# A change to a kernel

A Trainium2 kernel in Tile. Each change is traced through the code before it is run; then its result is given, and at the end why.

## The inputs

From the reference program:

~~~python
D_MODEL = 2048
BATCH = 1
SEQ = 256
DEPTH = 2
N_A = DEPTH // 2
N_B = DEPTH - N_A
POOL_WINDOWS = (2, 4, 8, 16)
N_POOL_GROUPS = len(POOL_WINDOWS)
POOL_GROUP = D_MODEL // N_POOL_GROUPS
N_DIFF_HEADS = D_MODEL // 256
DIFF_HEAD_DIM = D_MODEL // N_DIFF_HEADS // 2
V_HEAD_DIM = 2 * DIFF_HEAD_DIM
ROT_DIM = DIFF_HEAD_DIM // 4
ROPE_THETA = 500000.0
Q_BLOCK = 128
D_FF = -(-8 * D_MODEL // (3 * 256)) * 256
EPS = 1e-6
kernel_name = "yoco_pool_diffattn_hybrid"
_drawn_inputs = setup_inputs
def setup_inputs(seed: int = 0) -> dict:
    key = jax.random.key(seed)
    ks = jax.random.split(key, 20)
    f32 = jnp.float32
    D = D_MODEL
    def gain(k, shape):
        return 1.0 + 0.05 * jax.random.normal(k, shape, f32)
    return {
        "x": jax.random.normal(ks[0], (BATCH, SEQ, D), f32),
        "norm_mix_pre": gain(ks[1], (DEPTH, D)),
        "norm_mix_post": gain(ks[2], (DEPTH, D)),
        "norm_ffn_pre": gain(ks[3], (DEPTH, D)),
        "norm_ffn_post": gain(ks[4], (DEPTH, D)),
        "w_pool": jax.random.normal(ks[5], (N_A, N_POOL_GROUPS, POOL_GROUP, POOL_GROUP), f32) * POOL_GROUP ** -0.5,
        "pool_scale": 1.0 + 0.1 * jax.random.normal(ks[6], (N_A, D), f32),
        "kv_norm": gain(ks[7], (D,)),
        "w_kv": jax.random.normal(ks[8], (D, 2 * D), f32) * D ** -0.5,
        "w_q": jax.random.normal(ks[9], (N_B, D, D), f32) * D ** -0.5,
        "lambda_q1": 0.1 * jax.random.normal(ks[10], (N_B, DIFF_HEAD_DIM), f32),
        "lambda_k1": 0.1 * jax.random.normal(ks[11], (N_B, DIFF_HEAD_DIM), f32),
        "lambda_q2": 0.1 * jax.random.normal(ks[12], (N_B, DIFF_HEAD_DIM), f32),
        "lambda_k2": 0.1 * jax.random.normal(ks[13], (N_B, DIFF_HEAD_DIM), f32),
        "subln_gain": gain(ks[14], (N_B, V_HEAD_DIM)),
        "w_o": jax.random.normal(ks[15], (N_B, D, D), f32) * D ** -0.5,
        "w_ffn_gate": jax.random.normal(ks[16], (DEPTH, D, D_FF), f32) * D ** -0.5,
        "w_ffn_up": jax.random.normal(ks[17], (DEPTH, D, D_FF), f32) * D ** -0.5,
        "w_ffn_down": jax.random.normal(ks[18], (DEPTH, D_FF, D), f32) * D_FF ** -0.5,
    }
def setup_inputs(seed=0):
    import zlib
    import numpy as np
    out = dict(_drawn_inputs(seed))
    spreads = {}
    factors = {}
    for name, (base, spread) in spreads.items():
        noise = np.random.default_rng([zlib.crc32(name.encode()), seed]).standard_normal(out[name].shape)
        drawn = base * np.exp(spread * noise) if base else spread * noise
        out[name] = __import__('jax').numpy.asarray(drawn.astype(out[name].dtype))
    for name, factor in factors.items():
        out[name] = (out[name] * factor).astype(out[name].dtype)
    return out
~~~

## The kernel

This version passes the check below. Parts that the changes do not touch are left out, as marked.

~~~python
import math
from contextlib import ExitStack
import numpy as np
import concourse.bass as bass
import concourse.tile as tile
from concourse import mybir
from concourse.masks import make_identity
from concourse._compat import with_exitstack
F32 = mybir.dt.float32
F32R = mybir.dt.float32r
I32 = mybir.dt.int32
AF = mybir.ActivationFunctionType
ALU = mybir.AluOpType
AX = mybir.AxisListType
PSUM = bass.MemoryType.PSUM
P = 128
D = 2048
S = 256
NT = D // P
DFF = 5632
FT = DFF // P
NH = 8
HD = 128
VD = 256
ROT = 32
CB = 512
KC = 2
AHEAD = 3
RAWS = 11
LEAD = 8
QT = 4
SETS = 4
SLOTS = 68
def seven(i):
    return True
HASTE = 200
WINDOWS = (2, 4, 8, 16)
EPS = 1e-6
SPAN = 144
LAMBDA_INIT = 0.8 - 0.6 * math.exp(-0.3 * 1)
SCALE = HD ** -0.5
MASKED = -1e30
LAM = 5 * NT + 2
NCOL = LAM + 4
RSQRT_SEED = float(0x5F3759DF)
@with_exitstack
def yoco_kernel(ctx: ExitStack, tc: tile.TileContext, ins, out):
    nc = tc.nc
    const = ctx.enter_context(tc.tile_pool(name="const", bufs=1))
    hlp = ctx.enter_context(tc.tile_pool(name="hlp", bufs=SLOTS))
    wp = ctx.enter_context(tc.tile_pool(name="wp", bufs=3))
    tmp = ctx.enter_context(tc.tile_pool(name="tmp", bufs=2))
    tiny = ctx.enter_context(tc.tile_pool(name="tiny", bufs=2))
    dram = ctx.enter_context(tc.tile_pool(name="dram", bufs=1, space=bass.MemoryType.DRAM))
    psm = ctx.enter_context(tc.tile_pool(name="psm", bufs=6, space=PSUM))
    pss = ctx.enter_context(tc.tile_pool(name="pss", bufs=2, space=PSUM))
    count = [0]
    def uid(s):
        count[0] += 1
        return f"{s}_{count[0]}"
    def slot(dtype=F32):
        return hlp.tile([P, 512], dtype, tag="hl", name=uid("hl"))
    def bank():
        return psm.tile([P, 512], F32, tag="mm", name=uid("mm"))
    def side():
        return pss.tile([P, 512], F32, tag="ms", name=uid("ms"))
    def half(tag="h", bufs=4):
        return tmp.tile([P, 256], F32, tag=tag, name=uid(tag), bufs=bufs)
    def small(n, tag, dtype=F32, bufs=2):
        return tiny.tile([P, n], dtype, tag=tag, name=uid(tag), bufs=bufs)
    xrow = [[slot() for _ in range(4)] for _ in range(2)]
    x_in = ins["x"][0]
    for c in range(4):
        for tb in range(2):
            nc.sync.dma_start(xrow[tb][c], x_in[tb * P:(tb + 1) * P, c * CB:(c + 1) * CB])
    band = []
    for i in range(2):
        band.append(slot()[:, :2 * (SPAN + 16)].rearrange("p (g u) -> p g u", g=2))
        nc.sync.dma_start(band[i], ins["band"][:, 2 * i:2 * i + 2, :])
    cols = const.tile([P, NCOL], F32, name="cols")
    nc.gpsimd.dma_start(cols, ins["cols"])
    ident = const.tile([P, P], F32, name="ident")
    make_identity(nc, ident)
    ones = const.tile([P, P], F32, name="ones")
    nc.gpsimd.memset(ones, 1.0)
    eps = const.tile([P, 1], F32, name="eps")
    nc.vector.memset(eps, EPS)
    mask = const.tile([P, 2 * P], F32, name="mask")
# ... lines 89 to 95 left out
    def piece(w, r, c0):
        pieces.append(w[r:r + KC * P, c0:c0 + CB].rearrange("(kt p) n -> p kt n", p=P))
        return len(pieces) - 1
    def plan_block(w, rows, c0):
        for r in range(0, rows, KC * P):
            plan.append(("split", piece(w, r, c0)))
    def plan_plain(w0, c0, w1, c1):
        for r in range(0, D, KC * P):
            for w, c in ((w0, c0), (w1, c1)):
                plan.append(("split", piece(w, r, c)))
    def plan_seven(w, c0, c1):
# ... lines 107 to 109 left out
        def at(r0, c):
            return [piece(w, r0 + i * KC * P, c) for i in range(n)]
# ... lines 112 to 118 left out
        t1 = [("t1", key, i) for i in range(n)]
        early = [("sum", t1[i], b11[i], b12[i], True, False) for i in range(n)]
        early += [("sum", b12[i], b12[i], b22[i], False, False) for i in range(n)]
        place = len(plan)
# ... lines 123 to 142 left out
    LEFT = (FT - 4 * SETS) // KC
    ORDER = []
# ... lines 145 to 174 left out
    PAIRS = (DFF // CB - 1) // 2
    def plan_ffn(l):
        w_g, w_u = ins["w_ffn_gate"][l], ins["w_ffn_up"][l]
        plan_plain(w_g, 2 * PAIRS * CB, w_u, 2 * PAIRS * CB)
        for i in range(PAIRS):
            for n, w in enumerate((w_g, w_u)):
                if seven(2 * i + n):
                    plan_seven(w, 2 * i * CB, (2 * i + 1) * CB)
                else:
                    plan_plain(w, 2 * i * CB, w, (2 * i + 1) * CB)
        plan_down(ins["w_ffn_down"][l])
# ... lines 186 to 205 left out
    ready = []
# ... lines 207 to 209 left out
    def load_weights(upto):
        while loaded[0] < min(upto, len(by_turn)):
            i = by_turn[loaded[0]]
            raw = wp.tile([P, KC, CB], F32, tag="wr", name=uid("wr"), bufs=RAWS)
            nc.sync.dma_start(raw, pieces[i])
            raws[i] = raw
            loaded[0] += 1
    gate = [None, None]
    def behind(i, ins):
        if gate[i] is not None:
            tc.add_manual_dep(
                ins.ins, gate[i].ins.name,
                mybir.DependencyInfo(mybir.DependencyClass.NoSync, mybir.DependencyReason.DATA), reason="queue")
    def taken(i):
        uses[i] -= 1
        got = raws[i]
        if not uses[i]:
            del raws[i]
        return got
    def stage_weights(upto):
        while len(ready) < upto and staged[0] < len(plan):
            op = plan[staged[0]]
            staged[0] += 1
            for i in (op[1:2] if op[0] == "split" else op[2:4]):
                if isinstance(i, int):
                    load_weights(turns_of[i] + 1)
            if op[0] == "sum":
                _, to, a, b, new, by_dma = op
                if new:
                    raws[to] = wp.tile([P, KC, CB], F32, tag="wr", name=uid("wr"), bufs=RAWS)
                dst, x0, x1 = taken(to), taken(a), taken(b)
                if by_dma:
                    nc.gpsimd.dma_start(dst, x0 if b == to else x1, accum_op=ALU.add)
                else:
                    behind(1, nc.vector.tensor_tensor(out=dst, in0=x0, in1=x1, op=ALU.add))
            else:
                src = taken(op[1])
                wh = wp.tile([P, KC, CB], F32R, tag="wh", name=uid("wh"), bufs=AHEAD + 1)
                wl = wp.tile([P, KC, CB], F32R, tag="wl", name=uid("wl"), bufs=AHEAD + 1)
                behind(0, nc.scalar.copy(wh, src))
                behind(1, nc.vector.tensor_tensor(out=wl, in0=src, in1=wh.bitcast(F32), op=ALU.subtract))
                ready.append((wh, wl))
            load_weights(loaded_for(staged[0]))
    seen = [0]
    met = [0]
    def loaded_for(step):
        while met[0] < step:
            op = plan[met[0]]
            met[0] += 1
            for i in (op[1:2] if op[0] == "split" else op[2:4]):
                if isinstance(i, int):
                    seen[0] = max(seen[0], turns_of[i] + 1)
        return seen[0] + LEAD
    used = [0]
    def take_weights():
        i = used[0]
        used[0] += 1
        got = ready[i]
        ready[i] = None
        return got
    def next_weights():
        stage_weights(used[0] + 1 + AHEAD)
        return take_weights()
    later = []
    def nothing():
        pass
    def run_later(n=1):
        for _ in range(min(n, len(later))):
            later.pop(0)()
    def parts(xs, k, tb):
        if isinstance(xs[k], tuple):
            c = (k % 2) * S + tb * P
            return xs[k][0][:, c:c + P], xs[k][1][:, c:c + P]
        return xs[k][:, tb * P:(tb + 1) * P], xs[k][:, S + tb * P:S + (tb + 1) * P]
    def triple(ps, x, w, j, first, last):
        nc.tensor.matmul(ps, x[0], w[0][:, j, :], start=first, stop=False, skip_group_check=True)
        nc.tensor.matmul(ps, x[0], w[1][:, j, :], start=False, stop=False, skip_group_check=True)
        nc.tensor.matmul(ps, x[1], w[0][:, j, :], start=False, stop=last, skip_group_check=True)
    def group_plain(xs, feed=None, pace=lambda k0: 1, ahead=None):
        ps = [[bank() for _ in range(2)] for _ in range(2)]
        def product(tb, c, k0, w):
            for j in range(KC):
                k = k0 + j
                triple(ps[tb][c], parts(xs, k, tb), w, j, k == 0, k == NT - 1)
# ... lines 294 to 310 left out
        for k0 in range(k1, NT, KC):
# ... lines 312 to 318 left out
        return [[lambda tb=tb, c=c: ps[tb][c] for c in range(2)] for tb in range(2)]
    def group_seven(xs, mix, pace=1):
        x, y = bank(), bank()
        z = v = None
        def product(ps, side_of, first, n=QT):
            for k0 in range(0, n, KC):
                w = next_weights()
                for j in range(KC):
                    triple(ps, side_of(k0 + j), w, j, first and k0 + j == 0, False)
                run_later(pace)
        def keep(ps):
            s = slot()
            with tc.high_priority(offset=HASTE):
                nc.scalar.copy(s, ps)
            return s
        def of(name):
            hi, lo = mix[name]
            return lambda k: (hi[:, k * P:(k + 1) * P], lo[:, k * P:(k + 1) * P])
        product(x, lambda k: parts(xs, k, 0), True)
        u1 = keep(x)
        product(y, lambda k: parts(xs, QT + k, 0), True)
        product(x, of("s2"), False)
        u2 = keep(x)
        z = bank()
        product(z, of("s1"), True)
        d = slot()
        with tc.high_priority(offset=HASTE):
            nc.vector.tensor_tensor(out=d, in0=z, in1=u2, op=ALU.subtract)
        product(x, of("s3"), False)
        u3 = keep(x)
        v = bank()
        product(v, of("s4"), True)
        product(x, lambda k: parts(xs, QT + k, 1), False)
        ps = [[y, v], [x, z]]
        for k0 in range(2 * QT, NT, KC):
            for c in range(2):
                w = next_weights()
                for tb in range(2):
                    for j in range(KC):
                        k = k0 + j
                        triple(ps[tb][c], parts(xs, k, tb), w, j, False, k == NT - 1)
                run_later(pace)
        def sum_of(ps, other, op):
            def get():
                s = slot()
                with tc.high_priority(offset=HASTE):
                    nc.vector.tensor_tensor(out=s, in0=ps, in1=other, op=op)
                return s
            return get
        return [
            [sum_of(y, u1, ALU.add), sum_of(v, d, ALU.add)],
            [lambda: x, sum_of(z, u3, ALU.subtract)],
        ]
    def block_r(xs, done, feed=None, tail=0, ps=None, k_from=0, pace=1):
        fresh = ps is None
        if fresh:
            ps = [bank() for _ in range(2)]
        end = len(xs) - 1
        def product(tb, k0, w):
            for j in range(KC):
                k = k0 + j
                triple(ps[tb], parts(xs, k, tb), w, j, fresh and k == 0, k == end)
        tail *= KC
        for k0 in range(k_from, len(xs) - tail, KC):
            if feed is not None:
                feed(k0)
            w = next_weights()
            for tb in range(2):
                product(tb, k0, w)
            run_later(pace)
        if tail:
            k1 = len(xs) - tail
            ws = []
            stage_weights(used[0] + AHEAD + 1)
            for k0 in range(k1, len(xs), KC):
                if feed is not None:
                    feed(k0)
                ws.append(take_weights())
                product(0, k0, ws[-1])
            done(0, ps[0])
            for i, w in enumerate(ws):
                product(1, k1 + i * KC, w)
                if i + 1 < len(ws):
                    stage_weights(used[0] + i + 1)
            done(1, ps[1])
        else:
            for tb in range(2):
                done(tb, ps[tb])
    def split(dst, src, gain):
        hi, lo = dst[:, :S], dst[:, S:]
        if gain is None:
            i0 = nc.scalar.copy(hi, src)
            i1 = nc.vector.tensor_tensor(out=lo, in0=src, in1=hi.bitcast(F32), op=ALU.subtract)
        else:
            i0 = nc.scalar.mul(hi, src, gain)
            i1 = nc.vector.scalar_tensor_tensor(
                out=lo, in0=src, scalar=gain, in1=hi.bitcast(F32), op0=ALU.mult, op1=ALU.subtract)
        return i0, i1
    def rsqrt(src, scale, base=None, first=False):
        n = src.shape[1]
        a = small(n, "rs_a")
        if base is None:
            nc.vector.tensor_scalar(out=a, in0=src, scalar1=scale, scalar2=EPS, op0=ALU.mult, op1=ALU.add)
        else:
            nc.vector.scalar_tensor_tensor(out=a, in0=src, scalar=scale, in1=base, op0=ALU.mult, op1=ALU.add)
        sd = small(n, "rs_sd")
        i0 = nc.scalar.activation(sd, src, AF.Sqrt, bias=eps if base is None else base, scale=scale)
        y = small(n, "rs_y")
        nc.vector.reciprocal(y, sd)
# ... lines 428 to 430 left out
        nc.vector.scalar_tensor_tensor(out=u, in0=y2, scalar=-0.5, in1=a, op0=ALU.mult, op1=ALU.mult)
        r = small(n, "rs_r", bufs=8)
        i1 = nc.vector.scalar_tensor_tensor(out=r, in0=u, scalar=1.5, in1=y, op0=ALU.add, op1=ALU.mult)
        if first:
            gate[:] = [i0, i1]
        return r
    def gain_at(c0):
        return lambda k: cols[:, c0 + k:c0 + k + 1]
    mix_pre = [gain_at(0), gain_at(NT)]
    ffn_pre = [gain_at(2 * NT), gain_at(3 * NT)]
    kv_gain = gain_at(4 * NT)
    lam_p = small(2, "lam_p")
    for i in range(2):
        nc.vector.tensor_tensor(
            out=lam_p[:, i:i + 1], in0=cols[:, LAM + 2 * i:LAM + 2 * i + 1],
            in1=cols[:, LAM + 2 * i + 1:LAM + 2 * i + 2], op=ALU.mult)
    ps = side()
    nc.tensor.matmul(ps[:, 0:2], ones, lam_p, start=True, stop=True)
    lam_e = small(2, "lam_e")
    nc.scalar.activation(lam_e, ps[:, 0:2], AF.Exp)
    neg_lam = const.tile([P, 1], F32, name="neg_lam")
    nc.vector.tensor_tensor(out=neg_lam, in0=lam_e[:, 1:2], in1=lam_e[:, 0:1], op=ALU.subtract)
    nc.vector.tensor_scalar(out=neg_lam, in0=neg_lam, scalar1=-LAMBDA_INIT, scalar2=None, op0=ALU.add)
    nc.scalar.activation(small(2, "warm"), lam_e, AF.Sqrt)
    subln = const.tile([P, 2], F32, name="subln")
    nc.vector.tensor_scalar(out=subln, in0=cols[:, 5 * NT:5 * NT + 2], scalar1=1.0 - LAMBDA_INIT, scalar2=None, op0=ALU.mult)
    def on_rows(v):
        rows = [None] * 4
        def load(c):
            if rows[c] is None:
                rows[c] = slot()
            nc.sync.dma_start(rows[c], v[c * CB:(c + 1) * CB].partition_broadcast(P))
        return rows, [lambda c=c: load(c) for c in range(4)]
    def mean_rsqrt(ss, first=False):
        ms = small(1, "ms")
        nc.vector.tensor_reduce(out=ms, in_=ss, axis=AX.X, op=ALU.add)
        return rsqrt(ms, 1.0 / D, None, first)
    def square(src, total):
        nc.scalar.activation(slot(), src, AF.Square, accum_out=total)
    def sums():
        return [small(4, "ss", bufs=4) for _ in range(2)]
    ss = sums()
    for c in range(4):
        square(xrow[0][c], ss[0][:, c:c + 1])
        nc.vector.scalar_tensor_tensor(
            out=slot(), in0=xrow[1][c], scalar=1.0, in1=xrow[1][c], op0=ALU.mult, op1=ALU.mult,
            accum_out=ss[1][:, c:c + 1])
    r = [mean_rsqrt(ss[tb], True) for tb in range(2)]
    bs0, bs1 = [], []
    for i in range(2):
# ... lines 481 to 492 left out
    stage_weights(1)
    scale_rows, loads = on_rows(ins["pool_scale"][0])
    post_rows, more = on_rows(ins["norm_mix_post"][0])
    for i in range(4):
        scale_rows[i], post_rows[i] = slot(), slot()
    loads[0]()
    more[0]()
    xs = [slot(F32R) for _ in range(NT)]
    def windows(k):
        g = k // 4
        ps = side()
        sl = slice((k % 4) * P, (k % 4 + 1) * P)
        nc.tensor.matmul(
            ps[:, :SPAN], xrow[0][g][:, sl], bs0[g], start=True, stop=False, skip_group_check=True)
        nc.tensor.matmul(
            ps[:, P:S], xrow[1][g][:, sl], bs1[g], start=False, stop=True, skip_group_check=True)
        ins = split(xs[k], ps[:, :S], mix_pre[0](k))
        if k == 1:
            gate[:] = ins
    def add(m, r, tb, c, sl=slice(0, CB)):
        return nc.vector.scalar_tensor_tensor(
            out=xrow[tb][c][:, sl], in0=m[tb][c][:, sl], scalar=r[tb],
            in1=xrow[tb][c][:, sl], op0=ALU.mult, op1=ALU.add)
    def residual(m, r, rest, gain, keep=None, full=None):
        xs = [slot(F32R) for _ in range(NT)]
        done = [0]
        def ahead(tb):
            if tb:
                for sl in (slice(0, 256), slice(256, 512)):
                    add(m, r, 1, 0, sl)
            ps = side()
            at = slice(tb * P, (tb + 1) * P)
            for k in range(4):
                nc.tensor.transpose(
                    out=ps[:, k * P:(k + 1) * P], in_=xrow[tb][0][:, k * P:(k + 1) * P], identity=ident)
            for k in range(4):
                hi, lo = xs[k][:, at], xs[k][:, S + tb * P:S + (tb + 1) * P]
                src = ps[:, k * P:(k + 1) * P]
                i0 = nc.scalar.mul(hi, src, gain(k))
                i1 = nc.vector.scalar_tensor_tensor(
                    out=lo, in0=src, scalar=gain(k), in1=hi.bitcast(F32), op0=ALU.mult, op1=ALU.subtract)
                if k == 1:
                    gate[:] = [i0, i1]
            if keep is not None:
                for i in range(2):
                    nc.vector.tensor_copy(
                        keep[i].rearrange("p (j t) -> p j t", j=2)[:, :, at],
                        ps[:, i * S:(i + 1) * S].rearrange("p (j t) -> p j t", j=2))
            for i in range(2 if full is not None else 0):
                if not tb:
                    full.append(slot())
                for j in range(2):
                    nc.scalar.mul(
                        full[i][:, j * S + tb * P:j * S + (tb + 1) * P],
                        ps[:, (2 * i + j) * P:(2 * i + j + 1) * P], gain(2 * i + j))
            if tb:
                behind(1, add(m, r, 0, 1))
                add(m, r, 1, 1)
                done[0] = 2
        def turn(i):
            ps = side()
            for j in range(2):
                k = 2 * i + j
                for tb in range(2):
                    nc.tensor.transpose(
                        out=ps[:, j * S + tb * P:j * S + (tb + 1) * P],
                        in_=xrow[tb][k // 4][:, (k % 4) * P:(k % 4 + 1) * P], identity=ident)
            for j in range(2):
                ins = split(xs[2 * i + j], ps[:, j * S:(j + 1) * S], gain(2 * i + j))
            if i == 0:
                gate[:] = ins
            if keep is not None:
                nc.vector.tensor_copy(keep[i], ps)
            if full is not None and i < QT:
                full.append(slot())
                for j in range(2):
                    nc.scalar.mul(full[i][:, j * S:(j + 1) * S], ps[:, j * S:(j + 1) * S], gain(2 * i + j))
        def feed(k0):
            while done[0] < min(NT // 2, k0 // 2 + 2):
                i = done[0]
                if i == 0:
                    add(m, r, 1, 0, slice(0, 128))
                    add(m, r, 1, 0, slice(128, 256))
                elif i == 1:
                    add(m, r, 1, 0, slice(256, 512))
                if i in (1, 3, 5):
                    c = (i + 1) // 2
                    behind(1, add(m, r, 0, c))
                    add(m, r, 1, c)
                turn(i)
                if i in (1, 2, 3) and rest:
                    behind(1, rest.pop(0)())
                done[0] += 1
        ss2 = sums()
        r_col = []
        def squares(c):
            for tb in range(2):
                square(xrow[tb][c], ss2[tb][:, c:c + 1])
        later[:0] = [nothing, nothing] + [f for c in range(4) for f in (lambda c=c: squares(c), nothing)] + [
            lambda: r_col.extend(mean_rsqrt(ss2[tb]) for tb in range(2)),
        ]
        return xs, feed, r_col, ahead
    def project(blocks, gain_rows, scale_rows=None, feed=None, tail=2, ready=None, sets=None, pool=False):
        m = [[None] * 4 for _ in range(2)]
        ss = sums()
        r = [None, None]
        base = [None, None]
        rest = []
        def finish(c, tb, ps):
            m[tb][c] = slot()
            src = ps
            if scale_rows is not None:
                src = m[tb][c]
                nc.vector.tensor_tensor(out=src, in0=ps, in1=scale_rows[c], op=ALU.mult)
            square(src, ss[tb][:, c:c + 1])
            if c == 2:
                base[tb] = small(1, "base")
                nc.vector.tensor_reduce(out=base[tb], in_=ss[tb][:, :3], axis=AX.X, op=ALU.add)
                nc.vector.tensor_scalar(
                    out=base[tb], in0=base[tb], scalar1=1.0 / D, scalar2=EPS, op0=ALU.mult, op1=ALU.add)
                nc.scalar.activation(small(1, "warm"), base[tb], AF.Sqrt)
            if c == 3:
                r[tb] = rsqrt(ss[tb][:, 3:], 1.0 / D, base[tb], True)
                rest.append(lambda: nc.vector.tensor_tensor(out=m[tb][c], in0=src, in1=gain_rows[c], op=ALU.mult))
                if ready is not None:
                    ready(tb, m, r, rest)
                elif tb == 0:
                    add(m, r, 0, 0)
            else:
                nc.vector.tensor_tensor(out=m[tb][c], in0=src, in1=gain_rows[c], op=ALU.mult)
        if pool:
            for c in range(2):
                block_r(blocks[c], lambda tb, ps: finish(c, tb, ps), lambda k0: feed(c, k0))
            ps = [[bank() for _ in range(2)] for _ in range(2)]
            stage_weights(used[0] + AHEAD + 1)
            ws = []
            def product(tb, c, k0, w):
                xs = blocks[c]
                for j in range(KC):
                    k = k0 + j
                    triple(ps[tb][c - 2], parts(xs, k, tb), w, j, k == 0, k == len(xs) - 1)
            for tb in range(2):
                for c in (2, 3):
                    for k0 in range(0, len(blocks[c]), KC):
                        if tb == 0:
                            feed(c, k0)
                            ws.append(take_weights())
                            product(tb, c, k0, ws[-1])
                        else:
                            product(tb, c, k0, ws.pop(0))
                            if ws:
                                stage_weights(used[0] + 4 - len(ws))
                    finish(c, tb, ps[tb][c - 2])
            return m, r, rest
        if sets is None:
            for c in range(4):
                block_r(blocks[c], lambda tb, ps: finish(c, tb, ps), feed and (lambda k0: feed(c, k0)),
                        tail if c == 3 else 0)
            return m, r, rest
        hs, side_of, loads, midway = sets
        for c in (0, 2):
            loads[c]()
            banks = {}
            def at(name):
                fresh = name not in banks
                if fresh:
                    banks[name] = side() if name == "c" else bank()
                return banks[name], fresh
            home = {"b11": "a", "b21": "y", "t2": "b", "t1": "e", "t3": "c", "b22": "v", "t4": "w"}
            left = iter(range(4 * SETS, FT, KC))
            for step in ORDER:
                if step is None:
                    k0 = next(left)
                    feed(c, k0)
                    w = next_weights()
                    for tb in range(2):
                        for j in range(KC):
                            ps, fresh = at("yw"[tb])
                            triple(ps, parts(hs, k0 + j, tb), w, j, fresh, False)
                else:
                    i, name = step
                    xs = side_of(c, i, name)
                    w = next_weights()
                    for j in range(KC):
                        ps, fresh = at(home[name])
                        triple(ps, xs(j), w, j, fresh, False)
                run_later()
            def total(a, b, op):
                s = slot()
                with tc.high_priority(offset=HASTE):
                    nc.vector.tensor_tensor(out=s, in0=a, in1=b, op=op)
                return s
# ... lines 685 to 689 left out
            u3 = total(banks["c"], u2, ALU.add)
            u2 = None
            loads[c + 1]()
            finish(c, 0, total(banks["y"], u1, ALU.add))
            finish(c, 1, total(banks["w"], u3, ALU.add))
            u1 = None
            ps = [banks["v"], banks["e"]]
            banks.clear()
            if c:
                midway()
            def done(tb, ps):
                finish(c + 1, tb, total(ps, (d, u3)[tb], (ALU.add, ALU.subtract)[tb]))
            block_r(hs, done, lambda k0: feed(c + 1, k0), tail if c else 0, ps, 4 * SETS)
        return m, r, rest
    fed = [0]
    def feed_windows(g, k0):
        if k0 == 0 and g < 3:
            loads[g + 1]()
            more[g + 1]()
        while fed[0] < min(NT, 4 * g + k0 + 4):
            windows(fed[0])
            fed[0] += 1
    m, r, rest = project([xs[4 * g:4 * g + 4] for g in range(4)], post_rows, scale_rows, feed_windows, pool=True)
    def mixes(full):
        n = QT // 2
        made = {}
        def total(name, a, b, op):
            out = made[name] = slot()
            o3 = out.rearrange("p (k t) -> p k t", k=QT)
            for i in range(n):
                nc.vector.tensor_tensor(out=o3[:, 2 * i:2 * i + 2, :], in0=a(i), in1=b(i), op=op)
        def block(half, tb):
            return lambda i: full[half * n + i].rearrange("p (k t) -> p k t", k=2)[:, :, tb * P:(tb + 1) * P]
        def sum_at(name):
            return lambda i: made[name].rearrange("p (k t) -> p k t", k=QT)[:, 2 * i:2 * i + 2, :]
        mix = {}
        def cut(name):
            hi, lo = slot(F32R), slot(F32R)
            nc.scalar.copy(hi, made[name])
            nc.vector.tensor_tensor(out=lo, in0=made[name], in1=hi.bitcast(F32), op=ALU.subtract)
            mix[name] = (hi, lo)
        steps = [
            lambda: total("s1", block(0, 1), block(1, 1), ALU.subtract),
            lambda: total("s2", sum_at("s1"), block(0, 0), ALU.subtract),
            lambda: cut("s2"),
            lambda: total("s4", sum_at("s2"), block(1, 0), ALU.add),
            lambda: cut("s1"),
            lambda: total("s3", block(0, 0), block(0, 1), ALU.subtract),
            lambda: cut("s4"),
            lambda: cut("s3"),
        ]
        return mix, steps
    def put_away():
        rest_at = dram.tile([S, D], F32, tag="rest", name=uid("rest"), bufs=2)
        for tb in range(2):
            for c in range(4):
                nc.gpsimd.dma_start(rest_at[tb * P:(tb + 1) * P, c * CB:(c + 1) * CB], xrow[tb][c])
                xrow[tb][c] = None
        def back():
            for c in range(4):
                for tb in range(2):
                    xrow[tb][c] = slot()
                    nc.gpsimd.dma_start(xrow[tb][c], rest_at[tb * P:(tb + 1) * P, c * CB:(c + 1) * CB])
        return back
    def hidden(xs, feed, r_col, full, ahead):
        ht = [None] * FT
        last = 2 * PAIRS
        back = []
        def turn_block(b, h):
            for i in range(2):
                def turn(i=i):
                    ps = side()
                    for j in range(2):
                        k = 2 * i + j
                        for tb in range(2):
                            nc.tensor.transpose(
                                out=ps[:, j * S + tb * P:j * S + (tb + 1) * P],
                                in_=h[tb][:, k * P:(k + 1) * P], identity=ident)
                    t = ht[4 * b + 2 * i] = slot()
                    nc.scalar.copy(t, ps)
                later.append(turn)
        def gated(src, tb):
            g = slot()
            nc.scalar.activation(g, src, AF.Silu, scale=r_col[tb])
            return g
        def times(src, g, tb):
            h = slot()
            nc.vector.scalar_tensor_tensor(
                out=h, in0=src, scalar=r_col[tb], in1=g, op0=ALU.mult, op1=ALU.mult)
            return h
        mix, steps = mixes(full)
        later.extend(steps)
        hs = [None] * FT
        mixed = [{} for _ in range(SETS)]
        def cut(hi, lo, src):
            nc.scalar.copy(hi, src)
            nc.vector.tensor_tensor(out=lo, in0=src, in1=hi.bitcast(F32), op=ALU.subtract)
        def ht_at(k):
            while ht[k] is None:
                run_later()
            return ht[k]
        def split_hidden(k):
            if hs[k] is None:
                hi, lo = slot(F32R), slot(F32R)
                cut(hi, lo, ht_at(k))
                hs[k] = hs[k + 1] = (hi, lo)
                if k >= 4 * SETS:
                    ht[k] = None
# ... lines 798 to 813 left out
        def set_sums(i):
# ... lines 815 to 819 left out
            def half_of(t, n):
                return t[:, n * S:(n + 1) * S].rearrange("p (k t) -> p k t", k=2)
# ... lines 822 to 833 left out
            def half_pair(hi, lo, a, b):
                return lambda j: (hi[:, a + j * P:a + (j + 1) * P], lo[:, b + j * P:b + (j + 1) * P])
            made["t2"] = half_pair(hi23, lo23, 0, 0)
            made["t3"] = half_pair(hi23, lo23, S, S)
            made["b22"] = half_pair(both, both, 0, S)
        def side_of(c, i, name):
            if not c:
                if name == "b11":
                    set_blocks(i)
                elif name == "b21":
                    set_sums(i)
                elif name == "t3" and i + 1 < SETS:
                    set_blocks(i + 1)
            got = mixed[i][name]
            if c and name == "t4":
                mixed[i].clear()
            return got
        def feed_hidden(c, k0):
            if not c:
                for k in range(k0, min(FT, k0 + 2 * KC), 2):
                    split_hidden(k)
        def ahead_of_down():
            set_blocks(0)
            split_hidden(4 * SETS)
        out = group_plain(xs, feed, lambda k0: 2 if k0 >= NT // 2 else 1, ahead)
        while not r_col:
            run_later()
        g = [gated(out[tb][0](), tb) for tb in range(2)]
        h = [times(out[tb][1](), g[tb], tb) for tb in range(2)]
        later.append(lambda: back.append(put_away()))
        turn_block(last, h)
        for i in range(PAIRS):
            g = None
            for n in range(2):
                if i == PAIRS - 1 and n == 1:
                    later.extend([nothing] * 16 + [ahead_of_down])
                if seven(2 * i + n):
                    while len(mix) < 4:
                        run_later()
                    out = group_seven(xs, mix)
                else:
                    out = group_plain(xs)
                if n == 0:
                    g = [[None, None], [None, None]]
                    for c in range(2):
                        for tb in range(2):
                            g[tb][c] = gated(out[tb][c](), tb)
                else:
                    for c in range(2):
                        h = [times(out[tb][c](), g[tb][c], tb) for tb in range(2)]
                        turn_block(2 * i + c, h)
        while not back:
            run_later()
        return hs, side_of, feed_hidden, back[0]
    full = []
    xs, feed, r_col, ahead = residual(m, r, rest, ffn_pre[0], full=full)
    hs, side_of, feed_hidden, back = hidden(xs, feed, r_col, full, ahead)
    xs = full = None
    post_rows, loads = on_rows(ins["norm_ffn_post"][0])
    m, r, rest = project(None, post_rows, feed=feed_hidden, sets=(hs, side_of, loads, back))
    xt = [slot() for _ in range(NT // 2)]
    xs, feed, r_col, ahead = residual(m, r, rest, kv_gain, xt)
    xq = [slot(F32R) for _ in range(NT)]
    full_q = []
    def part_of(k):
        return xt[k // 2][:, (k % 2) * S:(k % 2 + 1) * S]
    def fill(i):
        full_q.append(slot())
        for j in range(2):
            nc.scalar.mul(full_q[i][:, j * S:(j + 1) * S], part_of(2 * i + j), mix_pre[1](2 * i + j))
    rope = slot()[:, :4 * ROT].rearrange("p (b a d) -> p b a d", b=2, a=2)
    nc.scalar.dma_start(rope, ins["rope"].rearrange("(b p) a d -> p b a d", p=P))
    def rotated(src, tb):
        row = slot()
        nc.scalar.mul(row, src, r_col[tb])
        top = row.rearrange("p (h d) -> p h d", h=CB // HD)[:, :, :ROT]
        sw = half()[:, :CB // HD * ROT].rearrange("p (h d) -> p h d", h=CB // HD)
        n = ROT // 2
        for to, at in ((slice(0, n), slice(n, ROT)), (slice(n, ROT), slice(0, n))):
            nc.vector.tensor_tensor(
                out=sw[:, :, to], in0=top[:, :, at],
                in1=rope[:, tb, 1, to].unsqueeze(1).to_broadcast([P, CB // HD, n]), op=ALU.mult)
        nc.vector.tensor_tensor(
            out=top, in0=top, in1=rope[:, tb, 0, :].unsqueeze(1).to_broadcast([P, CB // HD, ROT]), op=ALU.mult)
        nc.vector.tensor_tensor(out=top, in0=top, in1=sw, op=ALU.add)
        return row
    def head_of(row, i):
        ps = side()
        for j in range(2):
            for tb in range(2):
                nc.tensor.transpose(
                    out=ps[:, j * S + tb * P:j * S + (tb + 1) * P],
                    in_=row[tb][:, (2 * i + j) * P:(2 * i + j + 1) * P], identity=ident)
        pair = slot()
        nc.scalar.copy(pair, ps)
        return pair
    keys = [None] * NH
    back = []
    def key(h, row, i):
        keys[h] = head_of(row, i)
    mix_q, steps = mixes(full_q)
    for c in range(2):
        if c == 0:
            got = group_plain(xs, feed, lambda k0: 2 if k0 >= NT // 2 else 1, ahead)
            while not r_col:
                run_later()
        else:
# ... lines 941 to 952 left out
    attn = [None] * NH
    def softmax(h, q):
        k = keys[h]
        at = []
        for qb in range(2):
            nk = (qb + 1) * P
            sc_ps = side()
            for j in range(2):
                nc.tensor.matmul(
                    sc_ps[:, j * nk:(j + 1) * nk], q[:, j * S + qb * P:j * S + (qb + 1) * P],
                    k[:, j * S:j * S + nk], start=True, stop=True)
            sc = slot()
            sc3 = sc[:, :2 * nk].rearrange("p (j k) -> p j k", j=2)
            nc.vector.scalar_tensor_tensor(
                out=sc3, in0=sc_ps[:, :2 * nk].rearrange("p (j k) -> p j k", j=2), scalar=SCALE,
                in1=mask[:, 2 * P - nk:].unsqueeze(1).to_broadcast([P, 2, nk]), op0=ALU.mult, op1=ALU.add)
            top = small(2, "sm_max")
            nc.vector.tensor_reduce(out=top, in_=sc3, axis=AX.X, op=ALU.max, negate=True)
            tot = small(2, "sm_sum")
            for j in range(2):
                nc.scalar.activation(
                    sc3[:, j, :], sc3[:, j, :], AF.Exp, bias=top[:, j:j + 1], accum_out=tot[:, j:j + 1])
            rec = small(2, "sm_rec")
            nc.vector.reciprocal(rec, tot)
            nc.vector.tensor_tensor(out=rec[:, 1:2], in0=rec[:, 1:2], in1=neg_lam, op=ALU.mult)
            a = half()
            nc.vector.tensor_scalar(
                out=a[:, :nk], in0=sc3[:, 0, :], scalar1=rec[:, 0:1], scalar2=None, op0=ALU.mult)
            nc.vector.scalar_tensor_tensor(
                out=a[:, :nk], in0=sc3[:, 1, :], scalar=rec[:, 1:2], in1=a[:, :nk], op0=ALU.mult, op1=ALU.add)
            at.append(a)
        attn[h] = at
    a_t = [None] * NH
    def turn(h):
        at = attn[h]
        ps = side()
        for i, (qb, kb) in enumerate(((0, 0), (1, 0), (1, 1))):
            nc.tensor.transpose(
                out=ps[:, i * P:(i + 1) * P], in_=at[qb][:, kb * P:(kb + 1) * P], identity=ident)
        a_t[h] = slot()
        nc.scalar.copy(a_t[h][:, :3 * P], ps[:, :3 * P])
    for c in range(2):
        while len(mix_q) < 4 or None in keys[:4 * c]:
            run_later()
        got = group_seven(xq, mix_q)
        for b in range(2):
            row = [rotated(got[tb][b](), tb) for tb in range(2)]
            for i in range(2):
                q = []
                h = 4 * c + 2 * b + i
                later.extend([
                    lambda q=q, row=row, i=i: q.append(head_of(row, i)), nothing,
                    lambda q=q, h=h: softmax(h, q.pop()), nothing,
                    lambda h=h: turn(h),
                ])
    xo = [slot(F32R) for _ in range(NT)]
    o_row = [None] * NH
    def values(h, v):
        hc = slice((h % 2) * VD, (h % 2 + 1) * VD)
        a = a_t[h]
        ps = side()
        nc.tensor.matmul(ps[:, :VD], a[:, 0:P], v[0][:, hc], start=True, stop=True)
        nc.tensor.matmul(ps[:, VD:], a[:, P:2 * P], v[0][:, hc], start=True, stop=False)
        nc.tensor.matmul(ps[:, VD:], a[:, 2 * P:3 * P], v[1][:, hc], start=False, stop=True)
        so = small(2, "o_ss")
        for qb in range(2):
            j = half()
            nc.scalar.activation(j, ps[:, qb * VD:(qb + 1) * VD], AF.Square, accum_out=so[:, qb:qb + 1])
        r = rsqrt(so, 1.0 / VD)
        o = o_row[h] = slot()
        for qb in range(2):
            nc.scalar.mul(o[:, qb * VD:(qb + 1) * VD], ps[:, qb * VD:(qb + 1) * VD], r[:, qb:qb + 1])
    def outputs(h):
        o = o_row[h]
        ps = side()
        for vb in range(2):
            for qb in range(2):
                nc.tensor.transpose(
                    out=ps[:, vb * S + qb * P:vb * S + (qb + 1) * P],
                    in_=o[:, qb * VD + vb * P:qb * VD + (vb + 1) * P], identity=ident)
        for vb in range(2):
            split(xo[2 * h + vb], ps[:, vb * S:(vb + 1) * S], subln[:, vb:vb + 1])
    post_rows, loads = on_rows(ins["norm_mix_post"][1])
    later.extend(loads)
    for b in range(4):
        v = [slot() for _ in range(2)]
        block_r(xs, lambda tb, ps: nc.scalar.mul(v[tb], ps, r_col[tb]), pace=2 if b else 1)
        hs = [2 * b, 2 * b + 1]
        vals = [lambda h=h, v=v: values(h, v) for h in hs]
        outs = [lambda h=h: outputs(h) for h in hs]
        steps = [vals[0], nothing, vals[1], outs[0], nothing, outs[1]]
        if b < 2:
            later[:0] = steps
        else:
            later.extend(steps)
    back[0]()
    m, r, rest = project([xo] * 4, post_rows, tail=4)
    full = []
    xs, feed, r_col, ahead = residual(m, r, rest, ffn_pre[1], full=full)
    hs, side_of, feed_hidden, back = hidden(xs, feed, r_col, full, ahead)
    xs = full = None
    def store(tb, m, r, rest):
        for c in range(4):
            if c == 3:
                rest.pop()()
            add(m, r, tb, c)
            nc.sync.dma_start(out[0, tb * P:(tb + 1) * P, c * CB:(c + 1) * CB], xrow[tb][c])
    post_rows, loads = on_rows(ins["norm_ffn_post"][1])
    project(None, post_rows, feed=feed_hidden, tail=AHEAD + 1, ready=store, sets=(hs, side_of, loads, back))
_ROWS = ["norm_mix_post", "norm_ffn_post", "pool_scale"]
_COLS = [
    "norm_mix_pre", "norm_ffn_pre", "kv_norm", "subln_gain", "lambda_q1", "lambda_k1", "lambda_q2", "lambda_k2",
]
_WEIGHTS = ["w_pool", "w_kv", "w_q", "w_o", "w_ffn_gate", "w_ffn_up", "w_ffn_down"]
def _tables():
# ... lines 1068 to 1071 left out
    for g, w in enumerate(WINDOWS):
# ... lines 1073 to 1076 left out
        band0[:, g] = (inside / n - one)[:, :16]
    half = ROT // 2
    inv = np.float32(500000.0) ** (-np.arange(0, ROT, 2, dtype=np.float32) / np.float32(ROT))
    ang = np.arange(S, dtype=np.float32)[:, None] * inv[None, :].astype(np.float32)
    c, s = np.cos(ang).T.astype(np.float32), np.sin(ang).T.astype(np.float32)
    rope_c = np.concatenate([c, c], 0)
    rope_s = np.concatenate([-s, s], 0)
    assert rope_c.shape == (2 * half, S)
    return {
        "band": np.concatenate([band, band0], axis=2),
        "rope": np.stack([rope_c.T, rope_s.T], 1),
    }
def kernel(**inputs):
    import concourse.bacc as bacc
    from concourse.bass_utils import run_bass_kernel_spmd
    nc = bacc.Bacc("TRN2", target_bir_lowering=False, num_devices=1, dynamic_dma_scratch_size=2048)
    arrays, aps = {}, {}
    given = {n: inputs[n] for n in ["x"] + _ROWS + _WEIGHTS}
    given["cols"] = np.concatenate([np.asarray(inputs[n]).reshape(-1, P) for n in _COLS]).T
    for name, a in {**given, **_tables()}.items():
        a = np.ascontiguousarray(a)
        arrays[f"in_{name}"] = a
        aps[name] = nc.dram_tensor(f"in_{name}", a.shape, mybir.dt.from_np(a.dtype), kind="ExternalInput").ap()
    out = nc.dram_tensor("out_0", (1, S, D), F32, kind="ExternalOutput").ap()
# ... lines 1101 to 1105 left out
~~~

## The check

Each version is built for the chip and then run in the instruction-level simulator with its race detector on. The run must end, and the outputs must be finite and agree with the reference within bounds. A version can fail by a data race, a semaphore race, a deadlock, NaN or inf, wrong values, a read of memory that it has not written, or a refusal by the build. The simulator fills memory that was never written with NaN and refuses most reads of bytes that still belong to an earlier tile. Tile gives a tile its slot at its first write; tiles of one tag take their slots in the order in which the code first writes them, while other ready work may be reordered; a deadlock over slots is found when the kernel is built.

## Change 1, to the kernel above

~~~diff
--- before.py
+++ after.py
@@ -72,7 +72,7 @@
     x_in = ins["x"][0]
     for c in range(4):
         for tb in range(2):
-            nc.sync.dma_start(xrow[tb][c], x_in[tb * P:(tb + 1) * P, c * CB:(c + 1) * CB])
+            (nc.sync, nc.scalar)[tb].dma_start(xrow[tb][c], x_in[tb * P:(tb + 1) * P, c * CB:(c + 1) * CB])
     band = []
     for i in range(2):
         band.append(slot()[:, :2 * (SPAN + 16)].rearrange("p (g u) -> p g u", g=2))
@@ -369,7 +369,7 @@
             [sum_of(y, u1, ALU.add), sum_of(v, d, ALU.add)],
             [lambda: x, sum_of(z, u3, ALU.subtract)],
         ]
-    def block_r(xs, done, feed=None, tail=0, ps=None, k_from=0, pace=1):
+    def block_r(xs, done, feed=None, tail=0, ps=None, k_from=0, pace=1, hold=None):
         fresh = ps is None
         if fresh:
             ps = [bank() for _ in range(2)]
@@ -400,7 +400,10 @@
                 product(1, k1 + i * KC, w)
                 if i + 1 < len(ws):
                     stage_weights(used[0] + i + 1)
-            done(1, ps[1])
+            if hold is None:
+                done(1, ps[1])
+            else:
+                hold.append(lambda: done(1, ps[1]))
         else:
             for tb in range(2):
                 done(tb, ps[tb])
@@ -451,6 +454,9 @@
     neg_lam = const.tile([P, 1], F32, name="neg_lam")
     nc.vector.tensor_tensor(out=neg_lam, in0=lam_e[:, 1:2], in1=lam_e[:, 0:1], op=ALU.subtract)
     nc.vector.tensor_scalar(out=neg_lam, in0=neg_lam, scalar1=-LAMBDA_INIT, scalar2=None, op0=ALU.add)
+    idle = side()
+    for _ in range(18):
+        nc.tensor.matmul(idle[:, :P], ones, ident, start=True, stop=True)
     nc.scalar.activation(small(2, "warm"), lam_e, AF.Sqrt)
     subln = const.tile([P, 2], F32, name="subln")
     nc.vector.tensor_scalar(out=subln, in0=cols[:, 5 * NT:5 * NT + 2], scalar1=1.0 - LAMBDA_INIT, scalar2=None, op0=ALU.mult)
@@ -513,7 +519,7 @@
         return nc.vector.scalar_tensor_tensor(
             out=xrow[tb][c][:, sl], in0=m[tb][c][:, sl], scalar=r[tb],
             in1=xrow[tb][c][:, sl], op0=ALU.mult, op1=ALU.add)
-    def residual(m, r, rest, gain, keep=None, full=None):
+    def residual(m, r, rest, gain, hold, keep=None, full=None):
         xs = [slot(F32R) for _ in range(NT)]
         done = [0]
         def ahead(tb):
@@ -549,6 +555,9 @@
                 behind(1, add(m, r, 0, 1))
                 add(m, r, 1, 1)
                 done[0] = 2
+            else:
+                for f in hold:
+                    f()
         def turn(i):
             ps = side()
             for j in range(2):
@@ -592,7 +601,7 @@
             lambda: r_col.extend(mean_rsqrt(ss2[tb]) for tb in range(2)),
         ]
         return xs, feed, r_col, ahead
-    def project(blocks, gain_rows, scale_rows=None, feed=None, tail=2, ready=None, sets=None, pool=False):
+    def project(blocks, gain_rows, scale_rows=None, feed=None, tail=2, ready=None, sets=None, pool=False, hold=None):
         m = [[None] * 4 for _ in range(2)]
         ss = sums()
         r = [None, None]
@@ -642,12 +651,15 @@
                             product(tb, c, k0, ws.pop(0))
                             if ws:
                                 stage_weights(used[0] + 4 - len(ws))
-                    finish(c, tb, ps[tb][c - 2])
+                    if tb == 0:
+                        finish(c, tb, ps[tb][c - 2])
+                    else:
+                        hold.append(lambda c=c: finish(c, 1, ps[1][c - 2]))
             return m, r, rest
         if sets is None:
             for c in range(4):
                 block_r(blocks[c], lambda tb, ps: finish(c, tb, ps), feed and (lambda k0: feed(c, k0)),
-                        tail if c == 3 else 0)
+                        tail if c == 3 else 0, hold=hold)
             return m, r, rest
         hs, side_of, loads, midway = sets
         for c in (0, 2):
@@ -699,7 +711,7 @@
                 midway()
             def done(tb, ps):
                 finish(c + 1, tb, total(ps, (d, u3)[tb], (ALU.add, ALU.subtract)[tb]))
-            block_r(hs, done, lambda k0: feed(c + 1, k0), tail if c else 0, ps, 4 * SETS)
+            block_r(hs, done, lambda k0: feed(c + 1, k0), tail if c else 0, ps, 4 * SETS, hold=hold)
         return m, r, rest
     fed = [0]
     def feed_windows(g, k0):
@@ -709,7 +721,8 @@
         while fed[0] < min(NT, 4 * g + k0 + 4):
             windows(fed[0])
             fed[0] += 1
-    m, r, rest = project([xs[4 * g:4 * g + 4] for g in range(4)], post_rows, scale_rows, feed_windows, pool=True)
+    hold = []
+    m, r, rest = project([xs[4 * g:4 * g + 4] for g in range(4)], post_rows, scale_rows, feed_windows, pool=True, hold=hold)
     def mixes(full):
         n = QT // 2
         made = {}
@@ -886,13 +899,15 @@
             run_later()
         return hs, side_of, feed_hidden, back[0]
     full = []
-    xs, feed, r_col, ahead = residual(m, r, rest, ffn_pre[0], full=full)
+    xs, feed, r_col, ahead = residual(m, r, rest, ffn_pre[0], hold, full=full)
     hs, side_of, feed_hidden, back = hidden(xs, feed, r_col, full, ahead)
     xs = full = None
     post_rows, loads = on_rows(ins["norm_ffn_post"][0])
-    m, r, rest = project(None, post_rows, feed=feed_hidden, sets=(hs, side_of, loads, back))
+    hold = []
+    m, r, rest = project(
+        None, post_rows, feed=feed_hidden, tail=4, sets=(hs, side_of, loads, back), hold=hold)
     xt = [slot() for _ in range(NT // 2)]
-    xs, feed, r_col, ahead = residual(m, r, rest, kv_gain, xt)
+    xs, feed, r_col, ahead = residual(m, r, rest, kv_gain, hold, xt)
     xq = [slot(F32R) for _ in range(NT)]
     full_q = []
     def part_of(k):
@@ -995,16 +1010,19 @@
         while len(mix_q) < 4 or None in keys[:4 * c]:
             run_later()
         got = group_seven(xq, mix_q)
+        to_q, to_a, to_t = [], [], []
         for b in range(2):
             row = [rotated(got[tb][b](), tb) for tb in range(2)]
             for i in range(2):
                 q = []
                 h = 4 * c + 2 * b + i
-                later.extend([
-                    lambda q=q, row=row, i=i: q.append(head_of(row, i)), nothing,
-                    lambda q=q, h=h: softmax(h, q.pop()), nothing,
-                    lambda h=h: turn(h),
-                ])
+                to_q.append(lambda q=q, row=row, i=i: q.append(head_of(row, i)))
+                to_a.append(lambda q=q, h=h: softmax(h, q.pop()))
+                to_t.append(lambda h=h: turn(h))
+        later.extend([
+            to_q[0], to_q[1], nothing, to_a[0], to_q[2], nothing, to_a[1], to_q[3], nothing, to_a[2],
+            to_t[0], nothing, to_a[3], to_t[1], nothing, to_t[2], nothing, nothing, to_t[3],
+        ])
     xo = [slot(F32R) for _ in range(NT)]
     o_row = [None] * NH
     def values(h, v):
@@ -1046,9 +1064,10 @@
         else:
             later.extend(steps)
     back[0]()
-    m, r, rest = project([xo] * 4, post_rows, tail=4)
+    hold = []
+    m, r, rest = project([xo] * 4, post_rows, tail=4, hold=hold)
     full = []
-    xs, feed, r_col, ahead = residual(m, r, rest, ffn_pre[1], full=full)
+    xs, feed, r_col, ahead = residual(m, r, rest, ffn_pre[1], hold, full=full)
     hs, side_of, feed_hidden, back = hidden(xs, feed, r_col, full, ahead)
     xs = full = None
     def store(tb, m, r, rest):
~~~

### Trace

1. The diff, hunk by hunk.
- The `x` loads for `tb == 1` move from the sync queue to the scalar queue; tiles are `xrow[1][c]`.
- `block_r` gains `hold`. With a tail, `done(1, ps[1])` can be stored instead of run.
- 18 fp32 matmuls `ones` x `ident` go into a new `side()` tile (tag `ms`, 2 banks).
- `residual` gains `hold`, and `ahead(0)` runs the stored functions after its own work.
- `project` passes `hold` in the plain, pool and sets paths. The pool path defers `finish(2,1)` and `finish(3,1)`.
- Callers create lists. The first down projection has tail 4 instead of 2.
- The attention steps in `later` are reordered: 19 entries per `c` instead of 20, with `to_q`, `to_a`, `to_t` interleaved. Affected tags: `h` (bufs 4), `ms` (2), `hl`, `sm_*`.

2. Scalar-queue load. `rope` is already loaded by `nc.scalar.dma_start`, and the Trainium skill's DMA page gives SP and ACT both as hardware-descriptor issuers. The eight tiles are disjoint, and Tile adds the completion waits for their readers. Closed.

3. Idle matmuls. `ones` and `ident` are written before by `gpsimd.memset` and `make_identity`. The output is `idle[:, :P]`, 128 fp32 columns in one bank, each with `start=True`. Nothing reads it, so it is released after the last matmul. No hazard.

4. Deferred finish, names. In the sets path `done` reads `c`, `d`, `u3` of `project`; the stored call comes after the loop, where `c` is 2, so `finish(3, 1, ...)` is right, and no printed line rebinds `u3` after its last `total`. In the pool path `c=c` is bound and `ps` stays the 2x2 list. `m`, `r`, `rest` are lists shared with `residual`. `ahead(1)` uses `r[1]`, which the stored `finish(3,1)` sets in `ahead(0)`. The call sites of `ahead` lie in the left-out part of `group_plain`.

5. Deferred finish, banks. Pool path: `ps[1][0]` and `ps[1][1]` are still held, and `group_plain` wants 4; 2 + 4 = 6 = `psm` bufs. Sets path: only `banks["e"]` is held by the deferral, 1 + 4 = 5. The stored finishes need no new `mm` bank, so no cycle there. The final `project` passes no `hold`, so it stores both halves directly.

6. Tail 4. `k1 = 44 - 8 = 36`. Four `wh` and four `wl` tiles are live against bufs `AHEAD + 1 = 4`. The restaging `stage_weights(used[0] + i + 1)` comes after `product(1, ...)` has used tile i. It fits exactly.

7. Attention order for one `c`, by index: 0 q0, 1 q1, 2 nothing, 3 a0, 4 q2, 5 nothing, 6 a1, 7 q3, 8 nothing, 9 a2, 10 t0, 11 nothing, 12 a3, 13 t1, 14 nothing, 15 t2, 16 and 17 nothing, 18 t3. Each `softmax` writes two tiles `a = half()` (tag `h`, 4 slots), and only `turn(h)` reads them last. After index 6 the four halves of a0 and a1 fill the tag until t0 at index 10.

8. Does a2 at index 9 deadlock alone? Its first half write waits for t0. Turn 0 needs a `ms` bank after both `sc_ps` tiles of a2. Those are released by the DVE `scalar_tensor_tensor` into `sc`, which needs no half. `sm_rec` has 2 slots for the two `qb`. So t0 can go ahead of the blocked write, and a2 gets its halves. The same holds for a3 and t1: a3's score banks are free of halves, and t1 follows them. No cycle inside one `c`.

9. What else takes a half near there? `values` has `j = half()`, first written by `nc.scalar.activation(j, ps[...], AF.Square, ...)`. When does it run relative to the second `c`? `group_seven` calls `run_later(pace)` 7 x 2 + 4 x 2 = 22 times. The 19 entries of `c == 0` fit in the `c == 1` group. The key steps queued before are in left-out lines; the 22 calls of the `c == 0` group drain up to 22 of them, and 25 would still leave nothing over at the end of `c == 1`. The queue then holds the 19 entries of heads 4 to 7, then 4 loads.

10. Value block `b == 0`: `len(xs) = 16`, KC 2, so 8 trips, pace 1, and 8 entries are popped: indices 0 to 7. That runs a0 (head 4) and a1 (head 5). Neither t0 nor t1 has run. All four `h` slots belong to `attn[4]` and `attn[5]`.

11. Then `later[:0] = steps` puts `values(0)`, nothing, `values(1)`, `outputs(0)`, nothing, `outputs(1)` in front of index 8. In code order the next first writes of tag `h` are the `j` tiles of `values(0)`. All four slots wait on `turn(4)` or `turn(5)`.

12. Can `turn(4)` overtake, as in step 8? Next first writes of tag `ms`: bank A for `values(0)`, B for `values(1)`, C for `outputs(0)`, D for `outputs(1)`, two score banks of head 6, then the bank of `turn(4)`. A is released only after both Squares and both `scalar.mul` on `ps`. The Squares need `j`, which needs a half. B likewise. C must wait for A or B, as `pss` has 2 slots, and `outputs(0)` also reads `o_row[0]`, which `values(0)` writes after its `rsqrt`. The bank of `turn(4)` comes after C in tag order.

13. The cycle: `j` of `values(0)` waits for `turn(4)`; `turn(4)` waits for a `ms` slot behind C; C waits for A; A waits for the Square that writes `j`. `turn(5)` is behind `turn(4)` on the same tag. Reordering ready work cannot break it, since every member waits on a slot or on data.

14. Did the old order have this? Old entries per head: q, nothing, a, nothing, t. Eight pops finish head 4 including its turn and leave head 5 after its softmax, so two halves are held and two are free for `j`. The new interleave is what fills the tag.

15. Sensitivity: one leftover key step would mean 7 pops, which still includes a1. Two would avoid the cycle, but that needs 27 queued key steps at the start of the first query group, which is unlikely.

16. Weighing: the deferrals, tail, idle matmuls and load split close. The attention reorder is forecast to give a slot deadlock over tags `h` and `ms`, found at build. It depends on no timing, only on the number of queued steps.

Verdict before the run: it deadlocks (chance of passing: 6 in 100).

### Result

The version deadlocked.

~~~text
DeadlockException: Deadlock detected!
Tile h_2099_8694 (needed by I-8695, InstActivation from kernel.py::1038) is waiting for a slot of tag 'h' of pool 'tmp' (bufs=4); all of that tag's slots are held by h_2055_8528, h_2061_8544, h_2078_8621, h_2084_8637.
Tile wh_2308_9473 (needed by I-9475, InstTensorCopy from kernel.py::249) is waiting for a slot of tag 'wh' of pool 'wp' (bufs=4); all of that tag's slots are held by wh_2273_9355, wh_2276_9373, wh_2279_9391, wh_2294_9431.
Tile wr_2331_9564 (needed by I-9565, InstDMACopy from kernel.py::214) is waiting for a slot of tag 'wr' of pool 'wp' (bufs=11); all of that tag's slots are held by wr_2250_9245, wr_2265_9296, wr_2269_9323, wr_2272_9341, wr_2275_9359, wr_2278_9377, wr_2281_9395, wr_2296_9435, wr_2310_9477, wr_2313_9495, wr_2327_9537.
If the tiles on a line above must be live at the same time, raise bufs= for their tag or give some of them another tag.
  line 1120, in kernel: with tile.TileContext(nc) as tc:
~~~

## Trying a fix

Step 13 found it: `h_2099_8694`, needed by activation I-8695, is the `j` of `values(0)`; the four holders are the halves of `attn[4]` and `attn[5]`. The blocked `wh` and `wr` tiles likely queue behind. The discarded squares can use `o`, keeping the new attention order.

~~~diff
--- before.py
+++ after.py
@@ -1034,9 +1034,9 @@
         nc.tensor.matmul(ps[:, VD:], a[:, 2 * P:3 * P], v[1][:, hc], start=False, stop=True)
         so = small(2, "o_ss")
+        o = o_row[h] = slot()
         for qb in range(2):
-            j = half()
-            nc.scalar.activation(j, ps[:, qb * VD:(qb + 1) * VD], AF.Square, accum_out=so[:, qb:qb + 1])
+            nc.scalar.activation(
+                o[:, qb * VD:(qb + 1) * VD], ps[:, qb * VD:(qb + 1) * VD], AF.Square, accum_out=so[:, qb:qb + 1])
         r = rsqrt(so, 1.0 / VD)
-        o = o_row[h] = slot()
         for qb in range(2):
             nc.scalar.mul(o[:, qb * VD:(qb + 1) * VD], ps[:, qb * VD:(qb + 1) * VD], r[:, qb:qb + 1])
~~~

`values` no longer takes an `h` slot, so bank A is released without `turn(4)`. The scaled outputs overwrite the squares after `rsqrt`. No space is added, and the order of `hl` first writes is unchanged; `o` is merely taken sooner. At `b == 1`, a2 still precedes t0, as it did for heads 0 to 3. The remaining risk is a later `hl` or `mm` deadlock from the deferred finishes, hidden until now; the counts make that unlikely. Chance of passing: 83 in 100.

The patched version passed the check.

The run confirms that the patch cures the fault: with `values` off tag `h`, the build ends and the check passes; the patched version was not run on a chip. No part of the change is given up; `o` is held from the Square instead of from the scaled copy. The new order still fills all four `h` slots before `turn(4)`, so a `half()` in `values` whose write must come before its PSUM bank is released would block again. The `wh` and `wr` waits were backlog: the patch leaves both tags and their `bufs` as they were, and the build ends.

## Why change 1 failed

The rule that decides the case is given with the check: tiles of one tag are first written in the order of the code. Work that is ready may be reordered, but `turn(4)` could not take an `ms` slot ahead of the banks that come before it, and those waited for a slot that only a turn could free. Before the change, eight pops included head 4's turn, so at least two `h` slots were free for `j`.

On a chip. The build stops while the instructions are being ordered, so no program exists and nothing reaches a chip.

The trace in hindsight. The forecast was right. Steps 10 to 13 decided it. The counts hold on recount: 19 entries, 22 calls, 25 key steps with nothing left over and 27 to avoid the cycle, 44 - 8 = 36. Steps 9 and 15 guessed the number of key steps in left-out lines; the deadlock agrees with that guess. Step 14 is exact only for at most 24 key steps, because the old order queued 20 entries: with 25, one entry is left over, and eight pops end before head 5's softmax but still include head 4's turn. Step 4 leaned on unseen lines where `d` is set and `ahead` is called. Steps 2 to 6, on the load split, the idle matmuls, the deferred finish and the tail, are borne out by the patched version, which passes with those lines unchanged. The trace named no second fault, and none showed.

To carry over. When queued steps are interleaved so that more results stay live, count the slots of their tag held at each point where other code, such as code put at the front of the queue, takes the same tag. Then check whether the step that frees them must itself wait for that code, by data or by the order of another tag, here PSUM tag `ms`.
